# A change to a kernel

A Trainium2 kernel in Tile. Each change is traced through the code before it is run; then its result is given, and at the end why.

## The inputs

From the reference program:

~~~python
D_MODEL = 1024
BATCH = 1
SEQ = 256
DEPTH = 1
N_MIXERS = 4
EPS = 1e-6
CONV_WIDTH = 31
HGRN_EXPAND = 128
HGRN_HEADS = D_MODEL // HGRN_EXPAND
HGRN_CHUNK = 64
POOL_WINDOWS = (2, 4, 8, 16)
POOL_GROUPS = len(POOL_WINDOWS)
POOL_DIM = D_MODEL // POOL_GROUPS
SB_HEADS = 16
SB_HEAD_DIM = D_MODEL // SB_HEADS
SB_BLOCK = 128
MOE_GROUPS = 4
MOE_EXPERTS_PER_GROUP = 8
MOE_EXPERTS = MOE_GROUPS * MOE_EXPERTS_PER_GROUP
MOE_TOP_K = 2
MOE_HIDDEN = D_MODEL // 2
MOE_BLOCK = 128
DEPTH_2 = 2
N_A = DEPTH_2 // 2
N_B = DEPTH_2 - N_A
H_A = 16
NOPE_A = 64
ROPE_A = 32
V_A = 64
Q_LORA = 768
KV_LORA = 256
WIDTH_A = H_A * V_A
QBLOCK = 128
H_B = 16
HD_B = 64
WIDTH_B = H_B * HD_B
MOBA_BLOCK = 256
MOBA_TOPK = 3
QCHUNK = 8
THETA = 10000.0
LN_EPS = 1e-5
RMS_EPS = 1e-6
ALPHA = (2 * DEPTH_2) ** 0.25
BETA = (8 * DEPTH_2) ** (-0.25)
_drawn_inputs = setup_inputs
def setup_inputs(seed=0):
    out = dict(first_inputs(seed))
    for name, value in second_inputs(seed + 1).items():
        if name != "x":
            out[name + "_2"] = value
    return out
def setup_inputs(seed=0):
    import zlib
    import numpy as np
    out = dict(_drawn_inputs(seed))
    spreads = {}
    factors = {'ada_b': 3.007,
     'norm_mix_g': 5.403,
     'conv_b_in': 8.0,
     'conv_b_dw': 7.356,
     'conv_ln_g': 4.909,
     'conv_ln_b': 6.692,
     'moe_b_rg': 8.0,
     'moe_b_re': 8.0,
     'mla_q_norm_2': 8.0,
     'mla_kv_norm_2': 8.0}
    for name, (base, spread) in spreads.items():
        noise = np.random.default_rng([zlib.crc32(name.encode()), seed]).standard_normal(out[name].shape)
        drawn = base * np.exp(spread * noise) if base else spread * noise
        out[name] = __import__('jax').numpy.asarray(drawn.astype(out[name].dtype))
    for name, factor in factors.items():
        out[name] = (out[name] * factor).astype(out[name].dtype)
    return out
~~~

## The kernel

This version passes the check below. Parts that the changes do not touch are left out, as marked.

~~~python
from contextlib import ExitStack
import concourse.bass as bass
import concourse.tile as tile
from concourse import mybir
F32 = mybir.dt.float32
F32R = mybir.dt.float32r
I32 = mybir.dt.int32
AF = mybir.ActivationFunctionType
OP = mybir.AluOpType
AX = mybir.AxisListType
P = 128
T = 256
NT = 2
D = 1024
KD = 8
E = 32
NS = E - 1
FIXED = 4
FH = 512
CAP = 64
TAPS = 31
PADL = 31
UW = PADL + T
VW = 284
EPS = 1e-6
NH = 16
QL = 768
KVL = 256
RD = 32
ALPHA = 4.0 ** 0.25
LN_EPS = 1e-5
BIG = 1.0e30
V_C, V_AB, V_MIX, V_FFN, V_BIN, V_BDW, V_LNG, V_LNB, V_QN, V_KN, V_FIN = 0, 8, 56, 64, 72, 88, 96, 104, 112, 118, 120
V_ROWS = 128
W_LG, W_LB = 0, 8
# ... lines 36 to 38 left out
CONV_PE = (4, 5, 6, 7)
VV_N = (1, 2)
VV_ACT = [(n, b) for n in VV_N for b in range(4)]
WSP = 4
HALVED = (3,)
ADA_AT = (2, 3)
CONV = ((0,), (4,), (1,), (5,), (6,), (2, 3), (7,))
PRE = 1
LAST_CUT = 4
RING_A = 3
RING_B = 3
RING_D_AT = (1, 2)
RING_D = 2
OVF_AT = 20
TC_ACT = (1,3,5,7)
SPLIT_AHEAD = 2
TC_FIRST = 3
TC_TAGS = ("pt", "pt", "sc2", "sc3")
KR_ACT = 1
KN_ACT = (1, 3)
ROT_Q = ("pj","sc3")
ROT_KV = ("pj", "sc0", "sc3", "sc1")
ROT_Q0 = ("pj", "pj")
ROT_OUT = ("pj", "pj", "sc0", "sc1")
ROT_B = ("pj", "pj", "sc0", "sc1")
QC_ACT = (0,1)
SPLIT_FIRST = 2
SPLIT_EARLY = 2
GATE_A = ()
GATE_B = (0, 1)
OUT_A = 4, 1
OUT_B = 4, 2
WARM = 3
SPLIT_WAIT = 2
FIN_ACT = ((0, 1), (1, 0))
CQ_FIRST = 2
def pieces():
    out = []
    def add(shape, *key):
        out.append((key, shape))
    def add_ada(v):
        for h in range(2):
            add((KD, 512), "ada", v * D + h * 512)
# ... lines 82 to 92 left out
    def add_moe(e, part):
        add(((KD, FH), (KD, FH), (4, D))[part], "moe", e, part)
# ... lines 95 to 117 left out
PIECES, WO_AT, MOE_FROM, MOE_TO = pieces()
class Weights:
    def __init__(self, nc, pools, ahead):
        self.nc, self.pools, self.ahead = nc, pools, ahead
        self.src, self.tiles, self.nload, self.nget, self.cap = [], [], 0, 0, 1 << 30
        self.named, self.cuts = {}, {}
    def add(self, ap, shape, pool=None):
        if pool is None:
            pool = self.pools.pop(0)
            self.pools.append(pool)
        self.src.append((ap, shape, pool))
    def fill(self, upto):
        while self.nload < min(upto, self.cap, len(self.src)):
            ap, shape, pool = self.src[self.nload]
            if callable(ap):
                ap = ap()
            n = 1
            for s in shape:
                n *= s
            t = self.named.get(pool, pool).tile([P, 4096], F32, name="w", tag="w")
            v = t[:, :n]
            if len(shape) == 2:
                v = v.rearrange("p (a b) -> p a b", a=shape[0])
            elif len(shape) == 3:
                v = v.rearrange("p (a b c) -> p a b c", a=shape[0], b=shape[1])
            h = n // self.cuts.get(self.nload, 1)
            for i in range(0, n, h):
                self.nc.sync.dma_start(t[:, i:i + h], ap[:, i:i + h])
            self.tiles.append(v)
            self.nload += 1
    def peek(self, n):
        self.fill(self.nget + n + 1)
        return self.tiles[self.nget + n]
    def get(self):
        i = self.nget
        self.fill(i + 1 + self.ahead)
        self.nget += 1
        t = self.tiles[i]
        self.tiles[i] = None
        return t
def build(tc, A, out, dbg=None, stop=None):
# ... lines 159 to 161 left out
    PSUM = bass.MemoryType.PSUM
    def dump(name, t):
        if name in dbg:
            nc.sync.dma_start(dbg[name], t)
    def mm(o, l, r, start, stop):
        ins = nc.tensor.matmul(o, l, r, start=start, stop=stop)
        if pe_order:
            tc.keep_in_program_order(ins)
        return ins
    def tr(o, i):
        ins = nc.tensor.transpose(o, i, ident)
        if pe_order:
            tc.keep_in_program_order(ins)
    pe_order = []
    const = ctx.enter_context(tc.tile_pool(name="const", bufs=1))
    ring_a = ctx.enter_context(tc.tile_pool(name="ring_a", bufs=RING_A))
    ctxR, ctxE = ExitStack(), ExitStack()
    ring_b = ctxR.enter_context(tc.tile_pool(name="ring_b", bufs=RING_B))
# ... lines 180 to 187 left out
    W = Weights(nc, order, 2 * (RING_A + RING_B))
    slot_expert = {}
    def expert_weights(i, n):
        if i not in slot_expert:
            slot_expert.clear()
            slot_expert[i] = nc.values_load(eidx[0:1, i:i + 1], engines=[mybir.EngineType.SP], min_val=i, max_val=i + 1,
                                            skip_runtime_bounds_check_because="an index and a comparison's result")
        return A["moe"][bass.ds(slot_expert[i], 1), n].rearrange("o p n -> p (o n)")
    flat, at = A["wst"], 0
# ... lines 197 to 215 left out
    rt = ctxR.enter_context(tc.tile_pool(name="rt", bufs=1))
    ctxH = ExitStack()
    hx = ctxH.enter_context(tc.tile_pool(name="hx", bufs=1, side="right"))
    pre = ctxB.enter_context(tc.tile_pool(name="pre", bufs=1))
    cst = const.tile([P, C_SEL], F32, name="cst")
    cstp = pre.tile([P, C_N - C_SEL], F32, name="cstp")
    vec = pre.tile([P, V_ROWS], F32, name="vec")
    vecl = const.tile([P, V_ROWS - V_QN], F32, name="vecl")
    x2 = pre.tile([P, NT, D], F32, name="x2")
    vraw = pre.tile([P, P], F32, name="vraw")
# ... lines 226 to 233 left out
    ones = pre.tile([P, P], F32, name="ones")
    nc.vector.memset(ones, 1.0)
    mean1 = pre.tile([P, P], F32, name="mean1")
    nc.vector.memset(mean1, 1.0 / D)
    crep = pre.tile([P, KD, 32], F32, name="crep")
    nident = pre.tile([P, P], F32R, name="nident")
    nc.vector.tensor_scalar(nident, ident, -1.0, None, op0=OP.mult)
    modc = const.tile([P, 48], F32, name="modc")
    zeros = pre.tile([P, 74], F32, name="zeros")
    nc.vector.memset(zeros, 0.0)
    aff = const.tile([P, 2, KD], F32, name="aff")
    small = const.tile([P, 16], F32, name="small")
    expn = const.tile([P, 8], F32, name="expn")
    nc.gpsimd.memset(expn, -0.5)
    def rsqrt(dst, ss, scale, eps):
        n = dst.shape[-1]
        nc.vector.tensor_scalar(dst, ss, scale, eps, op0=OP.mult, op1=OP.add)
        return nc.gpsimd.tensor_tensor(out=dst, in0=dst, in1=expn[:, :n], op=OP.pow)
    def split(hi, lo, src, eng=None):
        a = nc.scalar.copy(hi, src)
        return a, (eng or nc.vector).tensor_sub(lo, src, hi.bitcast(F32))
    def scaled_split(hi, lo, src, g):
        a = nc.scalar.activation(hi, src, AF.Identity, scale=g)
        return a, nc.vector.scalar_tensor_tensor(lo, src, g, hi.bitcast(F32), op0=OP.mult, op1=OP.subtract)
    def ada_steps(pt, w, ks, bias=None):
        for k in ks:
            j = k % 4
            if k >= 4 and bias is not None:
                r = V_AB + bias + j
                mm(pt[32 * j:32 * j + 32, P * j:P * j + P], ident[:, r:r + 1].to_broadcast([P, 32]), vraw, False, False)
            mm(pt[32 * j:32 * j + 32, :], crep[:, k, :], w[:, k, :], k < 4, k >= 4)
    def ada_sums(psp, w, bias=None):
        pt = psp.tile([P, 512], F32, name="adp", tag="adp")
        ada_steps(pt, w, range(KD), bias)
        return pt
    def ada_part(psp, pool, ps=None, bias=None):
        pt = ada_sums(psp, W.get(), bias)
        if ps is None:
            ps = pool.tile([P, 512], F32, name="ads", tag="ads")
        nc.scalar.copy(ps, pt)
        return ps
    def ada_cols(v, psp, pool):
        for h in range(2):
            ps = ada_part(psp, pool)
            pc = psp.tile([P, 4, 4, 32], F32, name="adc", tag="adc")
            for q in range(4):
                nc.tensor.transpose(pc[:, q].rearrange("p j r -> p (j r)"), ps[:, P * q:P * q + P], ident)
            c = slice(8 * v + 4 * h, 8 * v + 4 * h + 4)
            nc.vector.reduce_sum(modc[:, c], pc[:, :, :, 0], axis=AX.X)
            nc.vector.tensor_add(modc[:, c], modc[:, c], vec[:, V_AB + 8 * v + 4 * h:V_AB + 8 * v + 4 * h + 4])
    wk = ctxB.enter_context(tc.tile_pool(name="wk", bufs=2))
    ctxP = ExitStack()
    xy = ctxP.enter_context(tc.tile_pool(name="xy", bufs=1))
    ctxV = ExitStack()
    cv = ctxV.enter_context(tc.tile_pool(name="cv", bufs=1))
    ctxS = ExitStack()
    wsp = ctxS.enter_context(tc.tile_pool(name="wsp", bufs=WSP))
    psA = ctxB.enter_context(tc.tile_pool(name="psA", bufs=1, space=PSUM))
    psU = ctxB.enter_context(tc.tile_pool(name="psU", bufs=2, space=PSUM))
    wr = pre.tile([P, KD, 36], F32, name="wr")
    br = pre.tile([P, 36], F32, name="br")
    wdw = pre.tile([P, KD, TAPS], F32, name="wdw")
    pv = psU.tile([P, P], F32, name="pv", tag="tp")
# ... lines 297 to 307 left out
    sq = xy.tile([P, D], F32, name="sq", tag="up")
    st = pre.tile([P, 8], F32, name="st")
# ... lines 310 to 312 left out
    xn = xy.tile([P, NT, D], F32, name="xn", tag="y")
    for t in range(NT):
        nc.vector.tensor_scalar(xn[:, t, :], x2[:, t, :], st[:, 2 + t:3 + t], None, op0=OP.mult)
    def transpose_k(src, k):
        pt = psU.tile([P, T], F32, name="pt", tag="tp")
        for t in range(NT):
            nc.tensor.transpose(pt[:, P * t:P * t + P], src[:, t, P * k:P * k + P], ident)
        return pt
    ada_cols(1, psA, wk)
    xT = xy.tile([P, KD, T], F32, name="xT", tag="up")
# ... lines 323 to 328 left out
    def halves(w, c0):
        ws = []
        for i in range(2):
            wh = wsp.tile([P, 4, P], F32R, name="wh", tag="wh")
            wl = wsp.tile([P, 4, P], F32R, name="wl", tag="wl")
            split(wh, wl, w[:, 4 * i:4 * i + 4, c0:c0 + P])
            ws.append((wh, wl))
        return ws
    first = halves(W.peek(2), 0)
    ada_cols(0, psA, wk)
    hh = hx.tile([P, KD, T], F32R, name="hh")
    hl = hx.tile([P, KD, T], F32R, name="hl")
# ... lines 341 to 345 left out
    y = xy.tile([P, KD, T], F32, name="y", tag="y")
    def uproj(w, c0, ws=None):
        ws = ws or halves(w, c0)
        pu = psU.tile([P, T], F32, name="pu", tag="pu")
        n = 0
        for k in range(KD):
            wh, wl = ws[k // 4]
            for l, r in ((wh, hh), (wh, hl), (wl, hh)):
                mm(pu, l[:, k % 4, :], r[:, k, :], n == 0, n == 23)
                n += 1
        return pu
    def conv_taps(ms):
        for k in range(TAPS):
            for m in ms:
                u = up[:, m, k + 1:k + 1 + T]
                if k == 0:
                    nc.vector.tensor_scalar(y[:, m, :], u, wdw[:, m, 0:1], vec[:, V_BDW + m:V_BDW + m + 1],
                                            op0=OP.mult, op1=OP.add)
                else:
                    nc.vector.scalar_tensor_tensor(y[:, m, :], u, wdw[:, m, k:k + 1], y[:, m, :],
                                                   op0=OP.mult, op1=OP.add)
    def conv_pe(m, n):
        py = psU.tile([P, T], F32, name="py", tag="pu")
        cvp = (cv, cv2)[n % 2]
        vs = []
        wb = cvp.tile([P, 4, 8, 32], F32, name="wb")
        nc.scalar.dma_start(wb.rearrange("p b g c -> p (b g c)"), A["wbd"][n])
        for b in range(4):
            vv = cvp.tile([P, VW], F32, name="vv", tag=f"vv{b}")
# ... lines 375 to 377 left out
            else:
                pvv = psU.tile([P, VW], F32, name="pvv", tag="tp")
# ... lines 380 to 388 left out
    for q in range(4):
        w = W.get()
        for i in range(2):
# ... lines 392 to 394 left out
            if up is None:
                up = xy.tile([P, KD, UW], F32, name="up", tag="up")
                nc.gpsimd.memset(up[:, :, 0:PADL], 0.0)
            sg = wk.tile([P, T], F32, name="sg", tag="sg")
# ... lines 399 to 405 left out
    cv2 = ctxV.enter_context(tc.tile_pool(name="cv2", bufs=1))
    ring_c = ctxE.enter_context(tc.tile_pool(name="ring_c", bufs=1, side="right"))
# ... lines 408 to 410 left out
    mp = wk.tile([P, T], F32, name="mp", tag="mp", bufs=1)
    CONV_ORDER = [k for g in CONV for k in g]
    asum = wk.tile([P, T], F32, name="asum", tag="asum", bufs=1)
    def running_sum(i, acc, new, first):
        if i == first + 1:
            nc.gpsimd.tensor_add(acc, y[:, CONV_ORDER[first], :], new)
        elif i > first:
            nc.gpsimd.tensor_add(acc, acc, new)
    def products(col, src, stop):
        for t in range(NT):
            mm(pst[:, col + t:col + t + 1], src[:, P * t:P * t + P], mean1[:, 0:1], False, stop and t == NT - 1)
    def chunk_stats(i, k):
        sub = nc.vector.tensor_sub(y[:, k, :], y[:, k, :], mp)
        s2 = wk.tile([P, T], F32, name="s2", tag="sg" if i < 6 else "ads")
# ... lines 425 to 439 left out
    g2b = rt.tile([P, D], F32, name="g2b")
    def ada_at(i):
# ... lines 442 to 445 left out
        if i == ADA_AT[1]:
            ada_cols(3, psA, wk)
            sw = pre.tile([P, KD, 36], F32, name="sw")
            s36 = pre.tile([P, 36], F32, name="s36")
            nc.vector.tensor_tensor(out=sw, in0=wr, in1=modc[:, 24:32].unsqueeze(2).to_broadcast([P, KD, 36]), op=OP.mult)
            nc.vector.reduce_sum(s36, sw.rearrange("p k n -> p n k"), axis=AX.X)
            pc36 = psA.tile([P, 36], F32, name="pc36", tag="adc")
# ... lines 453 to 456 left out
    for group in CONV:
# ... lines 458 to 461 left out
        for k in group:
            if i == PRE - 1:
                pmp = psA.tile([P, T], F32, name="pmp", tag="pmu")
# ... lines 465 to 467 left out
                pms = psA.tile([P, T], F32, name="pms", tag="pmu")
                pst = psA.tile([P, 4], F32, name="pst", tag="adr")
# ... lines 470 to 472 left out
            elif i >= PRE:
                if i == KD - 1:
                    pe_order.append(1)
                chunk_stats(i, k)
            ada_at(i)
# ... lines 478 to 481 left out
    wsp = ctxP.enter_context(tc.tile_pool(name="wsp", bufs=WSP))
    xt = ctxP.enter_context(tc.tile_pool(name="xt", bufs=1))
    g1b = xt.tile([P, D], F32, name="g1b")
    nc.scalar.dma_start(g1b, A["vecs"][V_AB + 16:V_AB + 24, :].rearrange("r c -> (r c)").unsqueeze(0).to_broadcast([P, D]))
    def rows_of(w, k, in_order=False):
        wh = wsp.tile([P, 512], F32R, name="wh", tag="wh")
        wl = wsp.tile([P, 512], F32R, name="wl", tag="wl")
        for a in split(wh, wl, w[:, k, :]):
            if in_order:
                keep(a)
        return wh, wl
    keep = tc.keep_in_program_order
    wo = W.peek(wo_at - W.nget)
    wos = [rows_of(wo, k, True) for k in range(2)]
    def centre(*ks):
        for k in ks:
            keep(nc.vector.tensor_sub(y[:, k, :], y[:, k, :], pms))
    ga = [W.get(), W.get()]
    pga = [psA.tile([P, 512], F32, name="adp", tag=tag) for tag in ("adp", "adc")]
    gate1 = [wk.tile([P, 512], F32, name="ads", tag="ads") for h in range(2)]
    ada_steps(pga[0], ga[0], range(0, 6))
    keep(nc.vector.tensor_copy(st[:, 0:4], pst))
    keep(nc.vector.tensor_mul(st[:, 2:4], st[:, 2:4], st[:, 2:4]))
    keep(nc.vector.scalar_tensor_tensor(st[:, 0:2], st[:, 0:2], EPS, st[:, 2:4], op0=OP.add, op1=OP.subtract))
    nc.gpsimd.tensor_tensor(out=st[:, 0:2], in0=st[:, 0:2], in1=expn[:, 0:2], op=OP.pow)
    keep(nc.scalar.activation(small[:, 8:9], small[:, 0:1], AF.Silu))
    centre(0, 1)
    wos.append(rows_of(wo, 2, True))
    rst = wk.tile([P, T], F32, name="rst", tag="mp", bufs=1)
    for t in range(NT):
        keep(nc.vector.tensor_scalar(rst[:, P * t:P * t + P], ident, st[:, t:t + 1], None, op0=OP.mult))
    prs = psA.tile([P, T], F32, name="prs", tag="adr")
    mm(prs, ones, rst, True, True)
    ada_steps(pga[0], ga[0], range(6, 8))
    ada_steps(pga[1], ga[1], range(KD))
    wos.append(rows_of(wo, 3, True))
    del wo
    yh = xy.tile([P, KD, T], F32R, name="yh", tag="up")
    yl = xt.tile([P, KD, T], F32R, name="yl")
    yss = []
    for k in range(KD + 1):
        if k < KD:
            keep(nc.vector.tensor_mul(y[:, k, :], y[:, k, :], prs))
            yss.append(wk.tile([P, T], F32, name="ysl", tag="ht"))
            keep(nc.scalar.activation(yss[k], y[:, k, :], AF.Silu, scale=vec[:, V_LNG + k:V_LNG + k + 1],
                                      bias=vec[:, V_LNB + k:V_LNB + k + 1]))
            keep(nc.scalar.copy(yh[:, k, :], yss[k]))
            if k < 2:
                keep(nc.scalar.copy(gate1[k], pga[k]))
        if k:
            keep(nc.vector.tensor_sub(yl[:, k - 1, :], yss[k - 1], yh[:, k - 1, :].bitcast(F32)))
        if k + 2 < KD:
            centre(k + 2)
    del yss, ga, pga
    x2T = y
    pl = psA.tile([P, 72], F32, name="pl", tag="pmu")
    mm(pl, ones, zeros[:, 0:72], True, False)
    ss = pre.tile([P, 2, NT], F32, name="ss")
    def wout(po, t, k, wh, wl):
        c = slice(P * t, P * t + P)
        mm(po, yh[:, k, c], wh, k == 0, False)
        mm(po, yl[:, k, c], wh, False, False)
        mm(po, yh[:, k, c], wl, False, k == KD - 1)
    def residual(h, t, po, cut):
        n = 512 // cut
        for i in range(cut):
            c = slice(512 * h + n * i, 512 * h + n * i + n)
            r = wk.tile([P, n], F32, name="rg", tag="ads")
            nc.vector.tensor_mul(r, po[:, n * i:n * i + n], g1b[:, c])
            nc.vector.tensor_add(x2[:, t, c], x2[:, t, c], r)
        r = wk.tile([P, 512], F32, name="rq", tag="rq", bufs=1)
        nc.scalar.activation(r, x2[:, t, 512 * h:512 * h + 512], AF.Square, accum_out=ss[:, h, t:t + 1])
    pts = {}
    def turn(k, ts=(0, 1)):
        if k not in pts:
            pts[k] = psU.tile([P, T], F32, name="pt", tag="tp")
        for t in ts:
            tr(pts[k][:, P * t:P * t + P], x2[:, t, P * k:P * k + P])
        if ts[-1] == NT - 1:
            (nc.vector.tensor_copy if k % 2 else nc.scalar.copy)(x2T[:, k, :], pts.pop(k))
    def router(k):
        for t in range(NT):
            mm(pl[:, 36 * t:36 * t + 36], x2T[:, k, P * t:P * t + P], wr[:, k, :], False, k == KD - 1 and t == NT - 1)
    po = [psU.tile([P, 512], F32, name="po", tag="pu") for t in range(NT)]
    w = W.get()
    for k in range(KD):
        ws = wos[k] if k < WSP else rows_of(w, k)
        for t in range(NT):
            wout(po[t], t, k, *ws)
        if k in (3, 5):
            h = k // 2 - 1
            c = slice(512 * h, 512 * h + 512)
            pr = psA.tile([P, 512], F32, name="adw", tag="adc")
            mm(pr, sel, gate1.pop(0), True, True)
            nc.vector.tensor_add(g1b[:, c], pr, g1b[:, c])
            del pr
        if k == 4:
            ada_part(psA, wk, g2b[:, 0:512], 40)
    del wos, ws
    ada_part(psA, wk, g2b[:, 512:], 44)
    for t in range(NT):
        residual(0, t, po[t], 1)
    w = W.get()
    po = [psA.tile([P, 512], F32, name="po", tag="adr"), psU.tile([P, 512], F32, name="po", tag="pu")]
    for k in range(KD - 2):
        ws = rows_of(w, k)
        for t in range(NT):
            wout(po[t], t, k, *ws)
        del ws
        for i in range(2):
            if k >= KD - 4:
                router(2 * (k - KD + 4) + i)
        for i in range(2):
            if KD - 5 <= k < KD - 3:
                turn(2 * (k - KD + 5) + i)
    ws = [rows_of(w, k) for k in (KD - 2, KD - 1)]
    del w
    for t in range(NT):
        for i in range(2):
            wout(po[t], t, KD - 2 + i, *ws[i])
        residual(1, t, po[t], 1 + t)
    del ws, po
    def gate2(h):
        pr = psA.tile([P, 512], F32, name="adr", tag="adc")
        mm(pr, sel, g2b[:, 512 * h:512 * h + 512], True, True)
        return pr
    pr = gate2(0)
    nc.scalar.copy(g2b[:, 0:512], pr)
    for t in range(NT):
        for k in (4, 5):
# ... lines 612 to 617 left out
    dump("x2", x2)
    del yh, yl, y, x2T
    ctxP.close()
    xs = ctxE.enter_context(tc.tile_pool(name="xs", bufs=1, side="right"))
    ring_d = ctxE.enter_context(tc.tile_pool(name="ring_d", bufs=RING_D, side="right"))
# ... lines 623 to 626 left out
    rsqrt(st[:, 6:8], st[:, 4:6], 1.0 / D, EPS)
    nc.scalar.activation(expn[:, 4:5], st[:, 6:7], AF.Exp, scale=0.0)
    rs2 = rt.tile([P, NT], F32, name="rs2")
    nc.vector.tensor_copy(rs2, st[:, 6:8])
    xh2 = xs.tile([P, NT, D], F32R, name="xh2")
    xl2 = xs.tile([P, NT, D], F32R, name="xl2")
    dr = wk.tile([P, NT, P], F32, name="dr", tag="mp", bufs=1)
# ... lines 634 to 638 left out
    for t in range(NT):
        for j in range(2):
            pws.append(psA.tile([P, 512], F32, name="pw", tag=("adr", "adp")[j]) if t else
                       psU.tile([P, 512], F32, name="pw", tag="pu"))
# ... lines 643 to 645 left out
    def rest_of_rows(t):
        for j in range(2):
            keep(nc.scalar.copy(xl2[:, t, 512 * j:512 * j + 512], pws[2 * t + j]))
    lg = pre.tile([P, NT, 36], F32, name="lg")
# ... lines 650 to 652 left out
    posp = rt.tile([P, NT, E], F32, name="posp")
    turns = rt.tile([P, 2, E], F32, name="turns")
    eidx = rt.tile([1, E], I32, name="eidx")
    G = rt.tile([P, NT, E], F32, name="G")
    r1 = rt.tile([P, NT, 16], F32, name="r1")
# ... lines 658 to 660 left out
    g4 = rt.tile(B4, F32, name="g4")
    eq4 = pre.tile(B4, F32, name="eq4")
    em = pre.tile(B32, F32, name="em")
    t32 = rt.tile(B32, F32, name="t32")
    oh1 = rt.tile(B32, F32, name="oh1")
    oh2 = rt.tile(B32, F32, name="oh2")
    def first_max(val, n, mx, oh, tmp):
        b = [P, NT, n]
        nc.vector.reduce_max(mx, val, axis=AX.X)
        nc.vector.tensor_tensor(out=tmp, in0=val, in1=mx.to_broadcast(b), op=OP.is_lt)
        nc.vector.scalar_tensor_tensor(tmp, tmp, 64.0, i32[:, 0:n].unsqueeze(1).to_broadcast(b),
                                       op0=OP.mult, op1=OP.add)
        nc.vector.tensor_reduce(out=r1[:, :, 15:16], in_=tmp, op=OP.min, axis=AX.X)
        nc.vector.tensor_tensor(out=oh, in0=tmp, in1=r1[:, :, 15:16].to_broadcast(b), op=OP.is_equal)
# ... lines 675 to 683 left out
    first_max(em, E, m2, oh2, t32)
    keep(nc.vector.tensor_add(em, oh1, oh2))
    nc.vector.tensor_tensor(out=r1[:, :, 4:5], in0=m2, in1=m1, op=OP.subtract)
    keep(nc.scalar.activation(g4, g4, AF.Exp))
    keep(nc.scalar.copy(g2b[:, 512:], pr))
    rest_of_rows(0)
    keep(nc.scalar.activation(r1[:, :, 4:5], r1[:, :, 4:5], AF.Exp))
    rest_of_rows(1)
    pp = psA.tile([P, NT + 1, E], F32, name="pp", tag="adc")
    mm(pp[:, 0, :], tri, em[:, 0, :], True, True)
    mm(pp[:, 1, :], ones, em[:, 0, :], True, False)
    mm(pp[:, 1, :], tri, em[:, 1, :], False, True)
    mm(pp[:, 2, :], ones, em[:, 0, :], True, False)
    mm(pp[:, 2, :], ones, em[:, 1, :], False, True)
    keep(nc.vector.scalar_tensor_tensor(posp, pp[:, 0:NT, :], 1.0, em, op0=OP.add, op1=OP.mult))
    late, gone = turns[:, 0, :], turns[:, 1, :]
    keep(nc.vector.tensor_scalar(late, pp[:, 2, :], 0.5, 64.0, op0=OP.is_gt, op1=OP.mult))
    del pr, pws, pp
    ctxB.close()
    ring_f = ctxE.enter_context(tc.tile_pool(name="ring_f", bufs=1, side="right"))
    W.named["f"] = ring_f
    W.cap = moe_from + 3 * OVF_AT + 2 + RING_A + RING_B + 1 + RING_D + 1
    def take_turns():
        low, number = r1[:, 0, 14:15], slot64[:, 0:E]
        nc.vector.tensor_add(late, late, number)
        nc.vector.tensor_reduce(out=low, in_=late[:, FIXED:], op=OP.min, axis=AX.X)
        nc.vector.tensor_scalar(low, low, float(E), None, op0=OP.min)
        nc.vector.tensor_scalar(late, number, low, None, op0=OP.is_ge)
        nc.vector.tensor_scalar(gone, number, low, None, op0=OP.is_equal)
        nc.vector.scalar_tensor_tensor(eidx[:, 0:NS], late[0:1, 0:NS], -1.0, number[0:1, 0:NS], op0=OP.add, op1=OP.add)
        nc.vector.tensor_scalar(eidx[:, NS:], low[0:1, :], -1.0, None, op0=OP.add)
    def gates():
        nc.vector.reduce_sum(r1[:, :, 3:4], g4, axis=AX.X)
        nc.vector.scalar_tensor_tensor(r1[:, :, 5:6], r1[:, :, 4:5], 1.0, r1[:, :, 3:4], op0=OP.add, op1=OP.mult)
        nc.vector.reciprocal(r1[:, :, 5:6], r1[:, :, 5:6])
        nc.vector.tensor_mul(r1[:, :, 6:7], r1[:, :, 5:6], r1[:, :, 4:5])
        nc.vector.tensor_tensor(out=G, in0=oh1, in1=r1[:, :, 5:6].to_broadcast(B32), op=OP.mult)
        nc.vector.tensor_tensor(out=t32, in0=oh2, in1=r1[:, :, 6:7].to_broadcast(B32), op=OP.mult)
        nc.vector.tensor_add(G, G, t32)
    ctxC = ExitStack()
    mo = ctxC.enter_context(tc.tile_pool(name="mo", bufs=1))
    pacc = ctxC.enter_context(tc.tile_pool(name="pacc", bufs=1, space=PSUM))
    pme = ctxC.enter_context(tc.tile_pool(name="pme", bufs=2, space=PSUM))
    acc = [[pacc.tile([P, 512], F32, name=f"acc{t}{j}") for j in range(2)] for t in range(NT)]
    def one_hots(n, pcol, slots, tag="oh", first=False):
        oh = mo.tile([P, NT, n, CAP], F32R, name="oh", tag=tag)
        for t in range(NT):
            for i in range(n):
                ins = nc.vector.tensor_scalar(oh[:, t, i], slots, pcol(i, t), None, op0=OP.is_equal)
                if first:
                    keep(ins)
        return oh
    def gather(oh, xg, ks, w, pg=None):
        if pg is None:
            pg = pme.tile([P, 512], F32, name="pg", tag="x")
        for i, k in enumerate(ks):
            n = 0
            for t in range(NT):
                for x in (xh2, xl2):
                    mm(pg[:, w * i:w * i + w], x[:, t, P * k:P * k + P], oh[:, t].rearrange("p e s -> p (e s)"),
                       n == 0, n == 3)
                    n += 1
        for i, k in enumerate(ks):
            pk = pg[:, w * i:w * i + w]
            if k % 2:
                nc.vector.tensor_scalar(xg[:, k, :w], pk, aff[:, 1, k:k + 1], modc[:, 24 + k:25 + k],
                                        op0=OP.mult, op1=OP.add)
            else:
                nc.scalar.activation(xg[:, k, :w], pk, AF.Identity, scale=aff[:, 1, k:k + 1],
                                     bias=modc[:, 24 + k:25 + k])
    def scatter_matrix(oh, e):
        pt = pme.tile([P, NT, P + 2 * E], F32, name="pt2", tag="x")
        for t in range(NT):
            mm(pt[:, t, :], oh[:, t, e % 4:e % 4 + 2].rearrange("p e s -> p (e s)"), ig[:, 2 * E * t:2 * E * t + P + 2 * E],
               True, True)
        pt = pt.rearrange("p t q -> p (t q)")
        se = mo.tile([P, 2, T], F32R, name="se")
        gs = mo.tile([P, 2], F32, name="gs", tag="gs", bufs=2)
        c = slice(2 * E, 2 * E + T)
        nc.scalar.copy(se[:, 0, :], pt[:, c])
        for i in range(2):
            nc.scalar.copy(se[64 * i:64 * i + 64, 1, :], pt[64 - 64 * i:128 - 64 * i, c])
        nc.vector.tensor_reduce(out=gs, in_=pt.rearrange("p (b h e) -> p e b h", b=6, h=2)[:, e:e + 2, 0:6:5, :],
                                op=OP.add, axis=AX.XY)
# ... lines 768 to 770 left out
    def last_scatter_matrix(oh, e):
        pt = pme.tile([P, NT, P + 2 * E], F32, name="pt2", tag="pgu")
        for t in range(NT):
            mm(pt[0:64, t, :], oh[:, t, e % 4], ig[:, 2 * E * t:2 * E * t + P + 2 * E], True, True)
        pt = pt.rearrange("p t q -> p (t q)")
        se = mo.tile([P, T], F32R, name="se1", tag="hid")
        gs = mo.tile([P, 2], F32, name="gs", tag="gs", bufs=2)
        for i in range(2):
            nc.scalar.copy(se[64 * i:64 * i + 64, :], pt[0:64, 2 * E:2 * E + T])
        nc.vector.tensor_reduce(out=gs[0:64, 0:1], in_=pt[0:64].rearrange("p (b h e) -> p e b h", b=6, h=2)[:, e:e + 1, 0:6:5, :],
                                op=OP.add, axis=AX.XY)
        nc.vector.tensor_copy(gs[64:128, 0:1], gs[0:64, 0:1])
        return se, gs
    def gated_scatter_matrix(pc, gc, slots):
        pt = pme.tile([P, T], F32, name="pt3", tag="x")
        for t in range(NT):
            go = mo.tile([P, 2, CAP], F32, name="go", tag="hid")
            for i in range(2):
                nc.vector.tensor_scalar(go[:, i], slots, pc[:, t:t + 1], gc[:, t:t + 1], op0=OP.is_equal, op1=OP.mult)
            tr(pt[:, P * t:P * t + P], go.rearrange("p e s -> p (e s)"))
            del go
        se = mo.tile([P, T], F32, name="sef", tag="se")
        nc.scalar.copy(se, pt)
        return se
    def proj_in(pgu, i, xs, w, k0=0, n=KD):
        for k in range(k0, k0 + n):
            for j in range(2):
                mm(pgu[64 * j:64 * j + 64, 256 * i:256 * i + 256], xs(k), w[:, k - k0, 256 * j:256 * j + 256],
                   k == 0, k == KD - 1)
    def hidden(pgu):
        hid = mo.tile([P, 256], F32, name="hid", tag="hid")
        nc.scalar.activation(hid, pgu[:, 0:256], AF.Silu)
        nc.vector.tensor_mul(hid, pgu[:, 256:512], hid)
        return hid
    def hidden_t(hid):
        pt = pme.tile([P, 256], F32, name="pth", tag="x")
        for q in range(2):
            tr(pt[:, P * q:P * q + P], hid[:, P * q:P * q + P])
        hT = mo.tile([P, 2, 2, CAP], F32, name="hTe", tag="hTe")
        nc.vector.tensor_copy(hT, pt.rearrange("p (q j s) -> p q j s", q=2, j=2))
        return hT
    def proj_out(hT, swap, w, between=None, tag="x"):
        pys = pme.tile([P, 512], F32, name="pys", tag=tag)
        for c in range(4):
            j, q = c // 2, c % 2
            if c == 2 and between is not None:
                between()
            for i in range(2):
                o = 512 * (i ^ swap)
                mm(pys[64 * i:64 * i + 64, :], hT[:, q, j, :], w(c, o), c == 0, c == 3)
        return pys
    def overflow():
        with tc.For_i(0, E, 1) as e:
            ex = nc.values_load(eidx[0:1, bass.ds(e, 1)], engines=[mybir.EngineType.Pool], min_val=0, max_val=E - 1,
                                skip_runtime_bounds_check_because="an index of an expert")
            pc = mo.tile([P, NT], F32, name="pc", tag="pc")
            gc = mo.tile([P, NT], F32, name="gc", tag="gc")
# ... lines 828 to 830 left out
            def part(n, k, c=0):
                wt = mo.tile([P, 512], F32, name="wo", tag="yh1")
                q = (D * k + c) if n == 2 else 512 * k
                nc.gpsimd.dma_start(wt, A["moe"][bass.ds(ex, 1), n, :, q:q + 512].rearrange("o p n -> p (o n)"))
                return wt
            so = mo.tile([P, CAP], F32, name="so", tag="so")
            xg = mo.tile([P, KD, CAP], F32, name="xgo", tag="yl0")
            for r in range(1, T // CAP + 1):
# ... lines 839 to 842 left out
                pgu = pme.tile([P, 512], F32, name="pgu", tag="x")
# ... lines 844 to 849 left out
                ys = mo.tile([P, 512], F32, name="yse", tag="yh0")
                for j in range(2):
                    nc.vector.tensor_mul(ys[64 * j:64 * j + 64, :], pys[64 * j:64 * j + 64, :],
                                         g2b[64 * j:64 * j + 64, 512 * j:512 * j + 512])
                del pys, hid
                for t in range(NT):
                    for j in range(2):
                        mm(acc[t][j], se[64 * j:64 * j + 64, P * t:P * t + P], ys[64 * j:64 * j + 64, :], False, False)
                del se, ys
    def scatter(item, t, first, last, js=(1, 0)):
        for j in js:
            for q in range(2):
                ins = mm(acc[t][j], item[0][:, j, P * t:P * t + P], item[1][j][q], first and q == 0, last and q == 1)
        return ins
    def start(e, xg, i, pgu, w, half=None):
        k0, n = (0, KD) if half is None else (KD // 2 * half, KD // 2)
        proj_in(pgu, i, lambda k: xg[:, k, CAP * (e % 4):CAP * (e % 4) + CAP], w[:, k0:k0 + n], k0, n)
    def group(e):
        return (one_hots(4, lambda i, t: posp[:, t, e + i:e + i + 1], slot64, first=e == 0),
                mo.tile([P, KD, 4 * CAP], F32, name="xg", tag="xg"))
    def most_slots(mxi):
        mx = mo.tile([P, 2], F32, name="mx")
        nc.vector.reduce_max(mx[:, 0:1], posp.rearrange("p t e -> p (t e)"), axis=AX.X)
        pm = pme.tile([1, P], F32, name="pm", tag="x")
        nc.tensor.transpose(pm, mx[:, 0:1], ident)
        nc.vector.reduce_max(mx[0:1, 1:2], pm, axis=AX.X)
        nc.vector.tensor_copy(mxi, mx[0:1, 1:2])
    mxi = rt.tile([1, 1], I32, name="mxi")
    nxt = group(0)
    take_turns()
    W.fill(W.nget + W.ahead)
    gates()
    for q in range(4):
        gather(*nxt, range(2 * q, 2 * q + 2), 4 * CAP, acc[q // 2][q % 2])
    drop = mo.tile([P, NT, 2], F32, name="drop")
    for c in (posp, G):
        d = mo.tile([P, NT, E], F32, name="d", tag="so")
# ... lines 887 to 898 left out
    ig = mo.tile([P, P + 4 * E], F32R, name="ig")
    nc.scalar.copy(ig[:, 2 * E:2 * E + P], ident)
    for t in range(NT):
        c = (P + 2 * E) * t
        nc.scalar.copy(ig[:, c:c + E], G[:, t, :])
        nc.vector.tensor_sub(ig[:, c + E:c + 2 * E], G[:, t, :], ig[:, c:c + E].bitcast(F32))
    oh, xg = nxt
    nxt = done = hid = hn = None
    def ahead():
        nonlocal hn
        hn = hidden_t(hid)
    def put():
        for t in range(NT):
            scatter(done, t, e < 4, False)
    for e in range(NS):
        if e == OVF_AT:
            put()
        if e == OVF_AT:
            W.cap = 1 << 30
            rv = nc.values_load(mxi[0:1, 0:1], min_val=0, max_val=T + CAP)
            with tc.If(rv > CAP):
                overflow()
            rd = mo.tile([P, NT], F32, name="rd")
            nc.vector.reciprocal(rd, rs2)
            dg = mo.tile([P, 2, NT, P], F32R, name="dg", tag="yt")
# ... lines 924 to 930 left out
        if e == 0:
            pgu = pme.tile([P, 512], F32, name="pgu", tag="pgu")
# ... lines 933 to 938 left out
        if e + 1 < NS:
            pgu = pme.tile([P, 512], F32, name="pgu", tag="pgu")
# ... lines 941 to 946 left out
        if e % 2 == 0:
# ... lines 948 to 961 left out
            if e + 1 < NS:
                y = [[mo.tile([P, 512], F32R, name=f"y{q}{j}", tag=f"y{q}{j}") for q in "hl"] for j in range(2)]
            else:
                yz = mo.tile([P, 2, 512], F32R, name="yz", tag="xg")
# ... lines 966 to 977 left out
        yt = mo.tile([P, 512], F32, name="yt", tag="yt")
# ... lines 979 to 990 left out
    xq = ctxD.enter_context(tc.tile_pool(name="xq", bufs=1, side="right"))
    x2 = xq.tile([P, NT, D], F32, name="x3")
    sp = ctxD.enter_context(tc.tile_pool(name="sp", bufs=4, side="right"))
    class Splits:
        def __init__(self):
            self.plan, self.ready, self.held, self.n = [], [], {}, 0
            self.after = ()
        def add(self, piece, view, shape):
            self.plan.append((piece, view, shape))
        def make(self):
# ... lines 1001 to 1013 left out
            h = sp.tile([P, 1024], F32R, name="sh", tag="sh")[:, :m].rearrange(pat, **kw)
            l = sp.tile([P, 1024], F32R, name="sl", tag="sl")[:, :m].rearrange(pat, **kw)
# ... lines 1016 to 1020 left out
        def get(self):
            while self.n < len(self.plan) and len(self.ready) <= SPLIT_AHEAD:
                self.make()
            return self.ready.pop(0)
    S = Splits()
    def plan_chunks(piece, cs, k=KD):
        for c in cs:
            S.add(piece, lambda w, c=c: w[:, :, P * c:P * c + P], (k, P))
    def plan_rows(piece, n):
        for k0 in range(0, KD, 2):
            S.add(piece, lambda w, k0=k0: w[:, k0:k0 + 2, :], (2, n))
    def plan_kv(c, s_):
        S.add("ukv", lambda w: w.rearrange("p k (h s d) -> p k h s d", s=2, d=64)[:, :, 8 * c:8 * c + 8, s_, :],
              (2, 8, 64))
    def plan_q(i):
        for c in (2, 0, 1):
            S.add(f"uq{i}", lambda w, c=c: (w.rearrange("p k (h d) -> p k h d", d=96)[:, :, :, 64:96] if c == 2 else
                                            w.rearrange("p k (h d) -> p k h d", d=96)[:, :, 2 * c:2 * c + 2, 0:64]),
                  (6, 4, 32) if c == 2 else (6, 2, 64))
# ... lines 1040 to 1071 left out
    pw = pme.tile([P, 512], F32, name="pw", tag="pgu")
# ... lines 1073 to 1076 left out
    junk = mo.tile([P, KD, 4 * CAP], F32, name="junk", tag="xg").rearrange("p a b -> p (a b)")
    sts = const.tile([P, 16], F32, name="sts")
    bm = mo.tile([P, NT, 8], F32, name="bm", tag="so")
# ... lines 1080 to 1095 left out
    S.after = (a, v)[:SPLIT_WAIT]
# ... lines 1097 to 1102 left out
        S.ready, S.held = [], {}
# ... lines 1104 to 1106 left out
    tl = ctxD.enter_context(tc.tile_pool(name="tl", bufs=1))
    t8 = ctxD.enter_context(tc.tile_pool(name="t8", bufs=7))
    tw = ctxD.enter_context(tc.tile_pool(name="tw", bufs=2))
    ps = ctxD.enter_context(tc.tile_pool(name="ps", bufs=1, space=PSUM))
    tbl = tl.tile([P, T_N], F32, name="tbl")
    nc.scalar.dma_start(tbl, A["tbl"])
    one1 = tl.tile([P, 1], F32, name="one1")
    nc.vector.memset(one1, 1.0)
    v2 = tl.tile([P, 32], F32, name="v2")
    v2r = tl.tile([32, P], F32, name="v2r")
    nc.scalar.dma_start(v2r, A["vecs2"])
    def tab(a, n=T):
        return tbl[:, a:a + n]
    def rows(*aps):
        t = big("rows", shape=(2, D))
        for i, ap in enumerate(aps):
            nc.scalar.dma_start(t[:, i, :], ap.to_broadcast([P, D]))
        return t
    def big(name, dt=F32, shape=(KD, T)):
        return t8.tile([P, *shape], dt, name=name, tag="t8")
    def to_channels(ts, src, g_col, b_col, hi, lo):
        c = slice(P * ts[0], P * ts[-1] + P)
        n = P * len(ts)
        for k in range(KD):
            tag = TC_TAGS[k % len(TC_TAGS)]
            pt = ps.tile([P, n], F32, name="pt", tag=tag, bufs=2 if tag == "pt" else 1)
# ... lines 1133 to 1138 left out
            xf = tw.tile([P, n], F32, name="xf", tag="xf")
# ... lines 1140 to 1148 left out
    def accumulator(n):
        tag = rotation.pop(0)
        rotation.append(tag)
        return ps.tile([P, n], F32, name="pj", tag=tag, bufs=2 if tag == "pj" else 1)
    def proj_t(wh, wl, kk, xh, xl):
        po = accumulator(T)
        for k in range(kk):
            mm(po, wh(k), xh[:, k, :], k == 0, False)
            mm(po, wh(k), xl[:, k, :], False, False)
            mm_last[:] = mm(po, wl(k), xh[:, k, :], False, k == kk - 1),
        return po
    mm_last = []
    def chunk_t(kk, xh, xl, pat=None):
        wh, wl = S.get()
        if pat is not None:
            wh, wl = wh.rearrange(pat), wl.rearrange(pat)
        return proj_t(lambda k: wh[:, k], lambda k: wl[:, k], kk, xh, xl)
    def proj_tok(n, xh, xl, held=2, cut=1):
        pieces = [(0, accumulator(n), slice(0, n))]
        for i in range(cut):
            pieces.append((1, accumulator(n // cut), slice(n // cut * i, n // cut * (i + 1))))
        def part(t, po, cols, k0, wh, wl):
            c = slice(P * t, P * t + P)
            for k in range(2):
                q = k0 + k
                mm(po, xh[:, q, c], wh[:, k, cols], q == 0, False)
                mm(po, xl[:, q, c], wh[:, k, cols], False, False)
                mm(po, xh[:, q, c], wl[:, k, cols], False, q == KD - 1)
# ... lines 1177 to 1181 left out
        ws = [S.get() for i in range(held)]
# ... lines 1183 to 1187 left out
    def rope_end():
        dst, raw, rh, rl, rot, cos, sin = ropes.pop(0)
        pr = ps.tile([P, T], F32, name="pr", tag="pt", bufs=2)
# ... lines 1191 to 1196 left out
        t1 = tw.tile([P, T], F32, name="t1", tag="xf")
# ... lines 1198 to 1203 left out
    def rope_flush():
        while ropes:
            rope_end()
    spare = [0, 1, 2]
    def rope_t(dst, pin, rot, cos, sin):
        raw = tw.tile([P, T], F32, name="raw", tag="raw")
        nc.scalar.copy(raw, pin)
        rh = rl = last = None
        if rot.dtype == F32R:
            spare.append(spare.pop(0))
            rh, rl = (cqh[:, 2 * spare[0] + i] for i in range(2))
            last = split(rh, rl, raw)[1]
        ropes.append((dst, raw, rh, rl, rot, cos, sin))
        if len(ropes) > 1:
            rope_end()
        return last
    mask = tab(T_MASK)
    def scores(q, k):
        sc = [ps.tile([P, 384], F32, name=f"sc{h}", tag=f"sc{h}") for h in range(4)]
        for t in range(NT):
            n = P * (t + 1)
            o = P * t
            for h in range(4):
                mm(sc[h][:, o:o + n], q(h)[:, P * t:P * t + P], k(h)[:, 0:n], True, True)
        return sc
    def softmax(t, sc, scale, nscale):
        n = P * (t + 1)
        o = P * t
        sm = tw.tile([P, 4, n], F32, name="sm", tag=f"sm{t}")
        st = tw.tile([P, 16], F32, name="st", tag="st", bufs=4)
# ... lines 1234 to 1241 left out
        return sm, st
    def exps(t, sm, st, scale):
        for h in range(4):
            nc.scalar.activation(sm[:, h, :], sm[:, h, :], AF.Exp, bias=st[:, 4 + h:5 + h],
                                 scale=scale if isinstance(scale, float) else scale[:, t:t + 1],
                                 accum_out=st[:, 8 + h:9 + h])
        nc.vector.reciprocal(st[:, 12:16], st[:, 8:12])
    def attend(i, probs, v, sgate, ogh, ogl):
        pts = [tw.tile([P, 384], F32, name="pT", tag="pT", bufs=4) for j in range(4)]
        for t in range(NT):
# ... lines 1252 to 1254 left out
            for kc in range(t + 1):
                pt = ps.tile([P, 4, P], F32, name="ptp", tag="pt", bufs=2)
# ... lines 1257 to 1264 left out
        for c in range(2):
            po = ps.tile([P, T], F32, name="po", tag="pt", bufs=2)
# ... lines 1267 to 1273 left out
            og = tw.tile([P, T], F32, name="og", tag="xf")
            nc.vector.tensor_mul(og, po, sgate[:, c, :])
            split(ogh[:, cc, :], ogl[:, cc, :], og)
    def mixer(xh, xl, queries, keys, v, scale, nscale, ogh, ogl, gate_first):
# ... lines 1278 to 1280 left out
        for i in range(4):
# ... lines 1282 to 1284 left out
            sg = tw.tile([P, 2, T], F32, name="sg", tag="sg")
# ... lines 1286 to 1300 left out
    def out_norm(xtok, ogh, ogl, write, held, cut):
        z = big("z", shape=(NT, D))
        bs = tw.tile([P, NT, 2 * cut, 6], F32, name="bs", tag="bs")
        mv = tw.tile([P, NT, 2], F32, name="mv", tag="mv")
        rs = tw.tile([P, NT, 2], F32, name="rs", tag="rs")
# ... lines 1306 to 1342 left out
    cqh = tl.tile([P, 6, T], F32R, name="cqh")
    cql = tl.tile([P, 6, T], F32R, name="cql")
    sqq = big("sqq", shape=(6, T))
    def latent_q(i):
        pq = chunk_t(KD, xh, xl)
        a, v = scaled_split(cqh[:, i, :], cql[:, i, :], pq, vecl[:, i:i + 1])
        nc.scalar.activation(sqq[:, i, :], pq, AF.Square)
        if 0 < i < 5:
            nc.gpsimd.tensor_add(sqq[:, 0, :], sqq[:, 0, :], sqq[:, i, :])
        return v
    for i in range(CQ_FIRST):
        latent_q(i)
    ckh = tl.tile([P, 2, T], F32R, name="ckh")
    ckl = tl.tile([P, 2, T], F32R, name="ckl")
    for k in range(2):
        pt = ps.tile([P, T], F32, name="ptc", tag="pt", bufs=2)
# ... lines 1359 to 1362 left out
    kr4 = tl.tile([P, NT, 3, RD], F32, name="kr4")
    nc.vector.tensor_copy(kr4, kr3.unsqueeze(2).to_broadcast([P, NT, 3, RD]))
    ptk = ps.tile([P, T], F32, name="ptk", tag="sc2")
# ... lines 1366 to 1394 left out
    with tc.issue_after(pn_last.ins):
        pst = ps.tile([P, 8], F32, name="pst", tag="pt", bufs=2)
# ... lines 1397 to 1399 left out
        rq = tl.tile([P, 2 * NT], F32, name="rq")
# ... lines 1401 to 1406 left out
        wh, wl = (z.rearrange("p k h d -> p k (h d)") for z in S.get())
# ... lines 1408 to 1416 left out
    pv2 = ps.tile([P, 32], F32, name="pv2", tag="pt", bufs=2)
# ... lines 1418 to 1420 left out
    def mla_q(i):
        qc = tw.tile([P, 4, T], F32, name="qc", tag="qn")
# ... lines 1423 to 1438 left out
    def write4(t, z, mu, rs):
        r, nmr = rs[:, 0:1], rs[:, 1:2]
        nc.vector.scalar_tensor_tensor(nmr, mu, -1.0, r, op0=OP.mult, op1=OP.mult)
        for q in range(4):
            c = slice(256 * q, 256 * q + 256)
            if q % 2:
                a = nc.scalar.activation(x4n[:, t, c], z[:, c], AF.Identity, scale=r, bias=nmr)
            else:
                v = nc.vector.tensor_scalar(x4n[:, t, c], z[:, c], mu, r, op0=OP.subtract, op1=OP.mult)
        return a, v
# ... lines 1449 to 1454 left out
    def x4_part(m, after):
        with tc.issue_after(after.ins):
            t, c = m // 4, slice(512 * (m // 2 % 2), 512 * (m // 2 % 2) + 512)
            if m % 2:
                nc.vector.tensor_add(x4[:, t, c], x4[:, t, c], gb[:, 1, c])
            else:
                nc.vector.tensor_mul(x4[:, t, c], x4n[:, t, c], gb[:, 0, c])
# ... lines 1462 to 1465 left out
    def values(h):
        pvv = proj_tok(512, xh, xl)
        for t in range(NT):
            nc.scalar.mul(v[:, t, 512 * h:512 * h + 512], pvv[t][0], 0.5)
# ... lines 1470 to 1477 left out
    def moba_q(i):
        qn = tw.tile([P, 2, T], F32, name="qn", tag="qn")
        for c in range(2):
            rope_t([qn[:, c, :]], chunk_t(KD, xh, xl), r64, tab(T_COSB), tab(T_SINB))
        return lambda h: qn[64 * (h % 2):64 * (h % 2) + 64, h // 2, :]
# ... lines 1483 to 1504 left out
def host(inputs):
# ... lines 1506 to 1538 left out
    for dim, cc, ss, rr in ((RD, T_COSA, T_SINA, T_R32), (64, T_COSB, T_SINB, T_R64)):
# ... lines 1540 to 1543 left out
        tb[:, cc:cc + T] = np.tile(cos.T, (P // dim, 1))
        tb[:, ss:ss + T] = np.tile(sin.T, (P // dim, 1))
# ... lines 1546 to 1574 left out
def kernel(**inputs):
# ... lines 1576 to 1580 left out
    aps = {n: nc.dram_tensor("in_" + n, v.shape, mybir.dt.from_np(v.dtype), kind="ExternalInput").ap()
           for n, v in arrays.items()}
    out = nc.dram_tensor("out", (T, D), F32, kind="ExternalOutput").ap()
# ... lines 1584 to 1588 left out
~~~

## The check

Each version is built for the chip and then run in the instruction-level simulator with its race detector on. The run must end, and the outputs must be finite and agree with the reference within bounds. A version can fail by a data race, a semaphore race, a deadlock, NaN or inf, wrong values, a read of memory that it has not written, or a refusal by the build. The simulator fills memory that was never written with NaN and refuses most reads of bytes that still belong to an earlier tile. Tile gives a tile its slot at its first write; tiles of one tag take their slots in the order in which the code first writes them, while other ready work may be reordered; a deadlock over slots is found when the kernel is built. The race detector takes semaphore waits and drains, with what follows from them, as order. Queue order serves between TensorE's matmuls and transposes, except in the row-tile case below; on another engine it does not order a compute instruction's write after an earlier compute instruction's read, whatever the distance. It also counts as data races, when nothing orders them, two engines on one PSUM bank and 32-partition quadrant, reads included; two matmuls from different row tiles of one tiling mode into one bank and quadrant; and two Pool instructions in which different Q7 cores both read or both write the same 16 partitions, the cores being counted from each operand's start partition. A wait on an engine's compute instruction covers its earlier compute instructions. Most reads of SBUF or PSUM bytes last written under another tensor's name are refused, padding included.

## Change 1, to the kernel above

~~~diff
--- before.py
+++ after.py
@@ -518,21 +518,6 @@
     del wo
     yh = xy.tile([P, KD, T], F32R, name="yh", tag="up")
     yl = xt.tile([P, KD, T], F32R, name="yl")
-    yss = []
-    for k in range(KD + 1):
-        if k < KD:
-            keep(nc.vector.tensor_mul(y[:, k, :], y[:, k, :], prs))
-            yss.append(wk.tile([P, T], F32, name="ysl", tag="ht"))
-            keep(nc.scalar.activation(yss[k], y[:, k, :], AF.Silu, scale=vec[:, V_LNG + k:V_LNG + k + 1],
-                                      bias=vec[:, V_LNB + k:V_LNB + k + 1]))
-            keep(nc.scalar.copy(yh[:, k, :], yss[k]))
-            if k < 2:
-                keep(nc.scalar.copy(gate1[k], pga[k]))
-        if k:
-            keep(nc.vector.tensor_sub(yl[:, k - 1, :], yss[k - 1], yh[:, k - 1, :].bitcast(F32)))
-        if k + 2 < KD:
-            centre(k + 2)
-    del yss, ga, pga
     x2T = y
     pl = psA.tile([P, 72], F32, name="pl", tag="pmu")
     mm(pl, ones, zeros[:, 0:72], True, False)
@@ -564,10 +549,30 @@
             mm(pl[:, 36 * t:36 * t + 36], x2T[:, k, P * t:P * t + P], wr[:, k, :], False, k == KD - 1 and t == NT - 1)
     po = [psU.tile([P, 512], F32, name="po", tag="pu") for t in range(NT)]
     w = W.get()
-    for k in range(KD):
-        ws = wos[k] if k < WSP else rows_of(w, k)
-        for t in range(NT):
-            wout(po[t], t, k, *ws)
+    ys = [None] * KD
+    for k in range(-1, KD):
+        n = k + 1
+        if n < KD:
+            keep(nc.vector.tensor_mul(y[:, n, :], y[:, n, :], prs))
+            ys[n] = wk.tile([P, T], F32, name="ysl", tag="ht")
+            keep(nc.scalar.activation(ys[n], y[:, n, :], AF.Silu, scale=vec[:, V_LNG + n:V_LNG + n + 1],
+                                      bias=vec[:, V_LNB + n:V_LNB + n + 1]))
+            keep(nc.scalar.copy(yh[:, n, :], ys[n]))
+            if n < 2:
+                keep(nc.scalar.copy(gate1[n], pga[n]))
+                pga[n] = ga[n] = None
+        if n:
+            keep(nc.vector.tensor_sub(yl[:, k, :], ys[k], yh[:, k, :].bitcast(F32)))
+            ys[k] = None
+        if n + 2 < KD:
+            centre(n + 2)
+        if WSP <= n < KD:
+            wos.append(rows_of(w, n, True))
+        if not n:
+            continue
+        for t in range(NT):
+            wout(po[t], t, k, *wos[k])
+        wos[k] = None
         if k in (3, 5):
             h = k // 2 - 1
             c = slice(512 * h, 512 * h + 512)
@@ -577,7 +582,7 @@
             del pr
         if k == 4:
             ada_part(psA, wk, g2b[:, 0:512], 40)
-    del wos, ws
+    del wos
     ada_part(psA, wk, g2b[:, 512:], 44)
     for t in range(NT):
         residual(0, t, po[t], 1)
@@ -725,6 +730,7 @@
     pacc = ctxC.enter_context(tc.tile_pool(name="pacc", bufs=1, space=PSUM))
     pme = ctxC.enter_context(tc.tile_pool(name="pme", bufs=2, space=PSUM))
     acc = [[pacc.tile([P, 512], F32, name=f"acc{t}{j}") for j in range(2)] for t in range(NT)]
+    oh_last = []
     def one_hots(n, pcol, slots, tag="oh", first=False):
         oh = mo.tile([P, NT, n, CAP], F32R, name="oh", tag=tag)
         for t in range(NT):
@@ -732,6 +738,7 @@
                 ins = nc.vector.tensor_scalar(oh[:, t, i], slots, pcol(i, t), None, op0=OP.is_equal)
                 if first:
                     keep(ins)
+                    oh_last.append(ins)
         return oh
     def gather(oh, xg, ks, w, pg=None):
         if pg is None:
@@ -876,9 +883,10 @@
         nc.vector.tensor_copy(mxi, mx[0:1, 1:2])
     mxi = rt.tile([1, 1], I32, name="mxi")
     nxt = group(0)
-    take_turns()
+    with tc.issue_after(oh_last[-1].ins):
+        take_turns()
+        gates()
     W.fill(W.nget + W.ahead)
-    gates()
     for q in range(4):
         gather(*nxt, range(2 * q, 2 * q + 2), 4 * CAP, acc[q // 2][q % 2])
     drop = mo.tile([P, NT, 2], F32, name="drop")
~~~

### Trace

1. The hunks in order, without judgement.
 - Hunk 1 removes the separate loop that made `yss`, `yh`, `yl`, copied `gate1`, and called `centre(k + 2)`. That loop stood before `pl = psA.tile(... tag="pmu")` and before `mm(pl, ones, zeros[:, 0:72], True, False)`.
 - Hunk 2 puts the same work into the first output projection loop, for `k` from -1 to 7 with `n = k + 1`. It touches `y`, `prs` (tag "adr"), `ys` (wk tag "ht"), `yh`, `yl`, `gate1`, `pga` (tags "adp", "adc"), `pms` (tag "pmu"), and `wos` (wsp tags "wh", "wl"). `rows_of(w, n, True)` for n = 4 to 7 is now kept in program order.
 - Hunk 3 changes `del wos, ws` to `del wos`.
 - Hunks 4 and 5 record the kept one-hot instructions in `oh_last`.
 - Hunk 6 puts `take_turns()` and `gates()` under `tc.issue_after(oh_last[-1].ins)` and moves `W.fill` after `gates()`.

2. Indices of the new loop.
 - Trip k = -1, n = 0: `tensor_mul(y[:, 0])`, the Silu into `ys[0]`, the copy to `yh[:, 0]`, the copy of `gate1[0]`, no `tensor_sub`, `centre(2)`, then `continue`.
 - Trip k = 0, n = 1: the same for chunk 1, `yl[:, 0]`, `centre(3)`, then `wout` with k = 0.
 - Trip k = 3, n = 4: chunk 4, `yl[:, 3]`, `centre(6)`, `rows_of(w, 4, True)`, then `wout` with k = 3.
 - Trip k = 4, n = 5: chunk 5, `yl[:, 4]`, `centre(7)`, `rows_of(w, 5, True)`, `wout` with k = 4.
 - Trip k = 7, n = 8: only `yl[:, 7]` and `wout`.
 - Each chunk is centred before its multiply: 0 and 1 came from `centre(0, 1)`, and chunk n + 2 is centred two trips ahead. Every `yh` and `yl` chunk is written before the `wout` that reads it, so the data indices close.

3. Do the two slots of "ht" suffice? `ys[n]` is first written in trip n. Its last reader is the `tensor_sub` of trip n + 1. `ys[n + 2]` is first written after that `tensor_sub`, on trip n + 2. At most `ys[n]` and `ys[n + 1]` are live, so the order of the subtraction closes this.

4. Do the four slots of "wh" and "wl" suffice? `wos[0..3]` hold all four. `rows_of(w, 4, True)` at n = 4 needs the slots of `wos[0]`, whose last readers are the matmuls of `wout(po[t], t, 0, ...)`, traced in trip k = 0. Program order alone puts those readers first, so taken by itself the rotation is sound. The consequence is a real edge: the fifth split waits for the matmuls of `wout` with k = 0 to run.

5. PSUM tags of the gate: does "adw" (tag "adc") or the `ada_part` at k = 4 (tag "adp") meet a live `pga`? `pga[0]` and `pga[1]` are last read by the `gate1` copies at n = 0 and n = 1. The new tiles are written at k = 3 and k = 4, so `pga` is done by then. `prs` (tag "adr") is last read at n = 7, and the next "adr" tile, the second `po`, is first written after the loop. Both close.

6. The remaining PSUM tag is "pmu". The statistics code has `pms = psA.tile([P, T], F32, name="pms", tag="pmu")`, and psA is opened with `bufs=1`. `centre` reads it: `keep(nc.vector.tensor_sub(y[:, k, :], y[:, k, :], pms))`. The next tile of that tag is `pl`, and its first write is `mm(pl, ones, zeros[:, 0:72], True, False)`.
 Before the change all of `centre(0)` to `centre(7)` were traced before that `mm`. After it, only `centre(0, 1)` is. `centre(2)` to `centre(7)` are traced in trips n = 0 to 5, after the first write of `pl`.
 A tile's release depends on all its accessors, so the one slot of "pmu" is free for `pl` only after `centre(7)`. The question is whether that can still be satisfied by running the `mm(pl)` late.

7. What stands behind `mm(pl)` on TensorE? `pe_order.append(1)` ran at i == KD - 1 in the statistics loop, so `pe_order` is true here. Every `mm` therefore goes through `tc.keep_in_program_order(ins)`. The matmuls of `wout` with k = 0 are traced later and so may not be issued before `mm(pl)`. Delaying `mm(pl)` delays them all.

8. Can VectorE reach `centre(7)` without those matmuls? The kept VectorE order in the middle trips is:
 - n = 4: `tensor_mul(y[:, 4])`, `tensor_sub(yl[:, 3])`, `centre(6)`, then the `tensor_sub` of `rows_of(w, 4, True)`, which writes the fifth `wl`.
 - n = 5: `tensor_mul(y[:, 5])`, `tensor_sub(yl[:, 4])`, `centre(7)`.
 With `in_order` True, `for a in split(...)` calls `keep(a)` on both the ScalarE copy and the VectorE subtraction.
 `centre(2)` to `centre(6)` need no matmul of the loop and can run, but the fifth split cannot: its slots still belong to `wos[0]` (step 4).

9. The ring of waits in full.
 - `mm(pl)` waits for the slot of `pms`, hence for `centre(7)`.
 - `centre(7)` follows, in the kept VectorE order, `tensor_mul(y[:, 5])`, which is kept behind the add into `g1b` of trip k = 3.
 - That add reads `pr`, whose `mm` follows `wout` with k = 0 in the kept TensorE order.
 - `wout` with k = 0 follows `mm(pl)` in the kept TensorE order.
 No link is left to the scheduler: one is a slot release with its only slot taken, one is the read of `pr`, and the others are kept orders. ScalarE gives the same ring, since its kept copy into the fifth `wh` also precedes the Silu of chunk 5, which feeds later work.
 Could `pl` take another bank? The tag fixes its slots to one, as psA has `bufs=1`. The ring does not open.

10. Would the outcome rather be a stale read of `pms`? That would need `pl` to be written over a `pms` still to be read. The slot is handed over only after all accessors of `pms`, so `pl` never reaches the bank and the overwrite does not happen.

11. The remaining hunks. `one_hots(..., first=e == 0)` fills `oh_last` with eight instructions in `group(0)`, all on VectorE and traced before the block, so `oh_last[-1]` exists. `take_turns` and `gates` are VectorE only; the added edges point back to an earlier instruction and make no cycle. `W.fill` still follows `take_turns()`, which writes `eidx`, so a `values_load` made in it finds `eidx` already traced. `gates()` writes `G` before its first read in the `drop` loop. These close.

12. Weighing. The data flow of the fused loop is right, and the "ht", "adp", "adc" and "adr" tags close. The fault is that `pl` now takes the single "pmu" slot in trace order before `centre(2)` to `centre(7)` have read `pms`, while the kept orders and the four weight slots prevent those reads from finishing first. The ring is certain on every schedule and concerns slots, so the build should find it before any run. The forecast is a deadlock.

Verdict before the run: it deadlocks (chance of passing: 4 in 100).

### Result

The version deadlocked.

~~~text
DeadlockException: Deadlock detected!
Tile pl_1450 (needed by I-1451, InstMatmult from kernel.py::167) is waiting for a slot of tag 'pmu' of pool 'psA' (bufs=1); all of that tag's slots are held by pms_910.
Tile wh_1504 (needed by I-1506, InstTensorCopy from kernel.py::253) is waiting for a slot of tag 'wh' (without tag= or offset=, a tile's tag is its name) of pool 'wsp' (bufs=4); all of that tag's slots are held by wh_1398, wh_1402, wh_1425, wh_1444.
Tile w_1044 (needed by I-1045, InstDMACopy from kernel.py::145) is waiting for a slot of tag 'w' (without tag= or offset=, a tile's tag is its name) of pool 'ring_a' (bufs=3); all of that tag's slots are held by w_252, w_311, w_871.
Tile w_1127 (needed by I-1128, InstDMACopy from kernel.py::145) is waiting for a slot of tag 'w' (without tag= or offset=, a tile's tag is its name) of pool 'ring_b' (bufs=3); all of that tag's slots are held by w_1024, w_272, w_869.
Tile w_1406 (needed by I-1407, InstDMACopy from kernel.py::145) is waiting for a slot of tag 'w' (without tag= or offset=, a tile's tag is its name) of pool 'ring_c' (bufs=1); all of that tag's slots are held by w_867.
If the tiles on a line above must be live at the same time, raise bufs= for their tag or give some of them another tag.
  line 1592, in kernel: with tile.TileContext(nc) as tc:
~~~

## Trying a fix

Step 9 found this ring. In the message, `pl_1450` waits in `psA` for tag `pmu`, held by `pms_910`, and `wh_1504` waits in `wsp`, held by `wh_1398`, `wh_1402`, `wh_1425` and `wh_1444`. The first write of `pl` must follow `centre(7)` and must not precede the loop's `wout`.

~~~diff
--- before.py
+++ after.py
@@ -520,6 +520,4 @@
     yl = xt.tile([P, KD, T], F32R, name="yl")
     x2T = y
-    pl = psA.tile([P, 72], F32, name="pl", tag="pmu")
-    mm(pl, ones, zeros[:, 0:72], True, False)
     ss = pre.tile([P, 2, NT], F32, name="ss")
     def wout(po, t, k, wh, wl):
@@ -584,4 +582,6 @@
             ada_part(psA, wk, g2b[:, 0:512], 40)
     del wos
+    pl = psA.tile([P, 72], F32, name="pl", tag="pmu")
+    mm(pl, ones, zeros[:, 0:72], True, False)
     ada_part(psA, wk, g2b[:, 512:], 44)
     for t in range(NT):
~~~

The first `wout` no longer queues behind the write of `pl`, so the fifth split can take its slots, `centre(7)` can run, and only then does `pl` need `pmu`. Its first accumulating user, `router`, is still traced later, in the second projection. No tile or byte is added. The remaining risk is a second fault hidden in the fused loop or in the `issue_after` block, neither of which the build has yet passed. Chance of passing: 87 in 100.

The patched version passed the check.

The run confirms that with `pl` first written after the loop no ring of waits on slots is left; the patched version was not run on a chip. The cause's "must not precede the loop's `wout`" is too wide: the `wout` with k = 4 to 7 may come after it. The patch cures the fault and keeps all that the change moved. It gives up only the early `mm(pl)`. Directly after `centre(7)`, in trip n = 5, would also do by the code.

## Why change 1 failed

A tile's slot passes on only after all accessors of the earlier tile, and an instruction kept in order on an engine is not ordered ahead of the one traced just before it on that engine. Both rules come from how Tile orders a kernel when it is built. Before the change every `centre` was traced, and kept on VectorE, ahead of `mm(pl)` and of the loop's splits, so no read of `pms` depended on a `wout`.

On a chip. The build stops while the instructions are being ordered, so no program exists and nothing reaches a chip.

The trace in hindsight. The forecast was right. Steps 6 to 9 decided it. The message confirms the wait of `pl` for `pmu`; for the fifth split it names the wait of the ScalarE copy for a `wh` slot, not one for `wl`, since the subtraction needs that copy first. Step 8 holds: `centre(6)` comes before the add into `g1b` of trip k = 3, so only `centre(7)` is held back. Step 12's "before `centre(2)` to `centre(7)` have read `pms`, while the kept orders and the four weight slots prevent those reads" is too wide: the right value is `centre(7)` alone, and the kept orders with the read of `pr` hold it back without the four weight slots. Step 9's reason for ScalarE is false: the Silu of chunk 5 does not stand in front of `centre(7)`; ScalarE is not in the ring, its kept copy into the fifth `wh` only waits for `wout` with k = 0. Step 11 was not tested by the first result; the patched version keeps those hunks and passes, though no run tested them alone. No second fault showed.

To carry over. When kept-in-order work that reads a single-slot tile is moved into a later loop, check that the next tile of that tag is not still first written before the loop, by an instruction kept ahead of the work on which those moved reads come to wait.
